# A change to a kernel

A Trainium2 kernel in raw Bass. Each change is traced through the code before it is run; then its result is given, and at the end why.

## The inputs

From the reference program:

~~~python
D_MODEL = 1024
BATCH = 1
SEQ = 1024
DEPTH = 1
DEC_BATCH = 1
DEC_SEQ = 64
PAST_LEN = 512
CHUNK = 64
Q_BLOCK = 128
H_FOX = 8
HD_FOX = 64
D_FOX = H_FOX * HD_FOX
D_CONV = 512
CONV_WIDTH = 31
CONV_STATE = CONV_WIDTH - 1
H_MEM = 4
HD_MEM = 128
D_MEM = H_MEM * HD_MEM
N_MEM = 256
N_BRANCH = 3
PEER_HEADS = 8
PEER_NKEYS = 128
PEER_N = PEER_NKEYS * PEER_NKEYS
PEER_DK = 256
PEER_TOPK = 16
PEER_TOK_BLOCK = 128
EPS = 1e-6
OFF_Q = 0
OFF_K = OFF_Q + D_FOX
OFF_V = OFF_K + D_FOX
OFF_F = OFF_V + D_FOX
OFF_GLU = OFF_F + H_FOX
OFF_MQ = OFF_GLU + 2 * D_CONV
OFF_G = OFF_MQ + D_MEM
IN_COLS = OFF_G + N_BRANCH * D_MODEL
kernel_name = 'fox_conformer_memory_peer_stream_step'
_drawn_inputs = setup_inputs
def setup_inputs(seed: int = 0) -> dict:
    key = jax.random.key(seed)
    ks = iter(jax.random.split(key, 40))
    def nrm(shape, scale):
        return jax.random.normal(next(ks), shape, jnp.float32) * scale
    def gain(shape):
        return 1.0 + nrm(shape, 0.05)
    L = DEPTH
    return {
        'x_prompt': nrm((BATCH, SEQ, D_MODEL), 1.0),
        'x_sample': nrm((DEC_BATCH, DEC_SEQ, D_MODEL), 1.0),
        'mem_prompt': nrm((BATCH, N_MEM, D_MODEL), 1.0),
        'cache_fox_k': nrm((L, DEC_BATCH, PAST_LEN, H_FOX, HD_FOX), 1.0),
        'cache_fox_v': nrm((L, DEC_BATCH, PAST_LEN, H_FOX, HD_FOX), 1.0),
        'cache_fox_logf': jax.nn.log_sigmoid(2.5 + nrm((L, DEC_BATCH, PAST_LEN, H_FOX), 0.5)),
        'cache_conv': nrm((L, DEC_BATCH, CONV_STATE, D_CONV), 0.5),
        'cache_mem_k': nrm((L, DEC_BATCH, N_MEM, H_MEM, HD_MEM), 1.0),
        'cache_mem_v': nrm((L, DEC_BATCH, N_MEM, H_MEM, HD_MEM), 1.0),
        'norm1_w': gain((L, D_MODEL)),
        'w_in': nrm((L, D_MODEL, IN_COLS), D_MODEL ** -0.5),
        'b_forget': 2.5 + nrm((L, H_FOX), 0.5),
        'fox_q_norm': gain((L, HD_FOX)),
        'fox_k_norm': gain((L, HD_FOX)),
        'w_fox_o': nrm((L, D_FOX, D_MODEL), D_FOX ** -0.5),
        'w_dw': nrm((L, CONV_WIDTH, D_CONV), CONV_WIDTH ** -0.5),
        'b_dw': nrm((L, D_CONV), 0.02),
        'conv_ln_w': gain((L, D_CONV)),
        'conv_ln_b': nrm((L, D_CONV), 0.02),
        'w_conv_o': nrm((L, D_CONV, D_MODEL), D_CONV ** -0.5),
        'mem_norm_w': gain((L, D_MODEL)),
        'w_mem_kv': nrm((L, D_MODEL, 2 * D_MEM), D_MODEL ** -0.5),
        'mem_q_norm': gain((L, HD_MEM)),
        'mem_k_norm': gain((L, HD_MEM)),
        'w_mem_o': nrm((L, D_MEM, D_MODEL), D_MEM ** -0.5),
        'w_out': nrm((L, D_MODEL, D_MODEL), D_MODEL ** -0.5),
        'norm2_w': gain((L, D_MODEL)),
        'peer_w_q': nrm((L, D_MODEL, PEER_HEADS * PEER_DK), D_MODEL ** -0.5),
        'peer_keys1': nrm((L, PEER_HEADS, PEER_NKEYS, PEER_DK // 2), (PEER_DK // 2) ** -0.5),
        'peer_keys2': nrm((L, PEER_HEADS, PEER_NKEYS, PEER_DK // 2), (PEER_DK // 2) ** -0.5),
        'peer_u': nrm((L, PEER_N, D_MODEL), D_MODEL ** -0.5),
        'peer_v': nrm((L, PEER_N, D_MODEL), 0.3),
    }
def setup_inputs(seed=0):
    import zlib
    import numpy as np
    out = dict(_drawn_inputs(seed))
    spreads = {}
    factors = {'cache_fox_logf': 21.532,
     'fox_q_norm': 4.113,
     'b_dw': 2.803,
     'conv_ln_b': 4.258,
     'mem_q_norm': 7.335}
    for name, (base, spread) in spreads.items():
        noise = np.random.default_rng([zlib.crc32(name.encode()), seed]).standard_normal(out[name].shape)
        drawn = base * np.exp(spread * noise) if base else spread * noise
        out[name] = __import__('jax').numpy.asarray(drawn.astype(out[name].dtype))
    for name, factor in factors.items():
        out[name] = (out[name] * factor).astype(out[name].dtype)
    return out
~~~

## The kernel

This version passes the check below. Parts that the changes do not touch are left out, as marked.

~~~python
from contextlib import ExitStack
import concourse.bass as bass
from concourse import mybir
F32 = mybir.dt.float32
F32R = mybir.dt.float32r
U32 = mybir.dt.uint32
ALU = mybir.AluOpType
ACT = mybir.ActivationFunctionType
AX = mybir.AxisListType.X
P = 128
D = 1024
KC = D // P
SEQ = 1024
NT = SEQ // P
SAM = 64
# ... lines 16 to 21 left out
DC = 512
CT = DC // P
CW = 31
HIST = CW - 1
# ... lines 26 to 33 left out
S0 = 1
BANK = 512
CONV_OUT = SEQ + HIST + SAM
class Chain:
    def __init__(self, eng, sem):
        self.eng, self.sem, self.n = eng, sem, 0
        self.taken = 0
    def step(self, ins):
        ins.then_inc(self.sem, 1)
        self.n = self.n + 1
        self.taken += 1
# ... lines 45 to 50 left out
class Phase:
# ... lines 52 to 59 left out
    def sb(self, name, shape, dt=F32):
        return self.stack.enter_context(self.nc.sbuf_tensor(f"{self.tag}_{name}", shape, dt, side=self.side))
    def banks(self, name, n):
        return self.stack.enter_context(self.nc.psum_tensor(f"{self.tag}_{name}_ps", [P, n, BANK], F32))
    def sem(self, name, start=S0):
        sem = self.nc.alloc_semaphore(name=f"{self.tag}_{name}")
        if start:
            self.started.append(sem)
        return sem
    def start(self):
        engines = (self.nc.sync, self.nc.gpsimd, self.nc.scalar, self.nc.tensor, self.nc.vector)
        for k, sem in enumerate(self.started):
            engines[k % len(engines)].sem_inc(sem, S0)
        self.nc.all_engine_barrier()
    def sems(self, name, n, start=S0):
        return [self.sem(f"{name}{i}", start) for i in range(n)]
class Lent:
    def __init__(self, nc, side):
        self.nc, self.side, self.stack = nc, side, ExitStack()
    def __enter__(self):
        return self
    def __exit__(self, *a):
        return self.stack.__exit__(*a)
    def sb(self, name, shape, dt=F32):
        return self.stack.enter_context(self.nc.sbuf_tensor(name, shape, dt, side=self.side))
V_NORM1, V_MEMNORM, V_LNW, V_LNB, V_BDW, V_ROWS = 0, 8, 16, 20, 24, 28
TILE_ROWS = [P] * NT + [SAM]
SPANS = ((0, BANK), (BANK, BANK), (SEQ, SAM))
IN_CHUNKS = ("v", "mk", "mv", "ga", "gb", "q", "k", "mq")
NORMS = {"mk": DM, "q": DF, "k": DF, "mq": DM}
TURN_LAG = 2
W0_BY_VECTOR = 2
WARM = 8
# ... lines 93 to 98 stand in the diff
CACHED_RING = 2
DECAY_ROWS = 4
SCORE_ROWS = DF + DECAY_ROWS
DECAY_STORES = 24
class Group:
    def __init__(self, chunk, at, j=0):
        self.chunk, self.at, self.j = chunk, at, j
        self.kind = ("norm" if chunk in NORMS else "copy" if chunk in ("v", "mv") else chunk)
        self.rows = P if chunk in ("mk", "mv") else TILE_ROWS[at] if self.kind in ("norm", "copy") else P
def front_groups():
    groups = []
    for name in IN_CHUNKS:
        if name in ("mk", "mv"):
            groups += [Group(name, at) for at in range(NMEM // P)]
        elif name == "ga":
            groups += [Group("f", at) for at in range(len(SPANS))]
            groups += [Group(half, at, j) for j in range(CT) for half in ("ga", "gb") for at in range(len(SPANS))]
        elif name == "gb":
            continue
        else:
            groups += [Group(name, at) for at in range(NT + 1)]
    for i, g in enumerate(groups):
        g.i = i
        before = groups[:i]
        g.norm = sum(o.kind == "norm" for o in before)
        g.by_act = sum(o.kind == "copy" for o in before)
        g.kept = sum(o.kind in ("copy", "ga", "gb") for o in before)
        g.keys = sum(o.chunk in ("mk", "k") for o in before)
        g.span = sum(o.kind == "gb" for o in before)
    return groups
def front(nc, io, scr, c, first_head):
    groups = front_groups()
# ... lines 131 to 135 left out
    with Phase(nc, "front") as p:
# ... lines 137 to 142 left out
        y = p.sb("x_and_conv_y", [P, 2, CONV_OUT])
        x = [y[:, b, 0:D] for b in range(2)]
        with nc.sbuf_tensor("front_mem_T_upper", [P, KC, NMEM], F32R) as mh, nc.sbuf_tensor("front_mem_T_lower", [P, KC, NMEM], F32R) as ml:
            pass
        aT = p.sb("conv_input_T", [P, CT, 2 * HIST + SEQ + SAM])
        taps = p.sb("conv_taps", [P, CT, CW])
# ... lines 149 to 155 left out
        stage, stage_low = p.sb("turned", [P, 2, CT, P]), p.sb("turned_lower", [P, CT, P])
        ssx, rx = p.sb("x_sum", [P, 2]), p.sb("x_root", [P, 2])
        bias = p.sb("forget_bias", [HF, 1])
        past = p.sb("past_logf", [P, PAST // P, HF])
        logf = p.sb("logf_rows", [P, NT + 1, HF])
        hist = p.sb("conv_hist", [P, CT, HIST])
        pC, pT = p.banks("products", NB), p.banks("turned", 4)
        cached = p.sb("cached_rows", [P, CACHED_RING, BANK])
        whole = (stage[:].rearrange("p a c t -> p (a c) t"), cached[:].rearrange("p r (k t) -> p (r k) t", t=P))
        logits, run = aT[0:HF, 2, 0:SEQ + SAM], aT[0:HF, 3, 0:SEQ + SAM]
        key_row = rows[0:HF].rearrange("p a n -> p (a n)")[:, 0:SEQ + SAM]
        junk = glu[:].rearrange("p a n -> p (a n)")
        ends = glu[0:HIST]
        zeros = junk[0:HF, 0:SEQ]
        past_T, suffix, ones = (kept[0:HF, k, :] for k in range(ROW_RING))
        minus = squares[0:HF, :]
        s_vec, s_dw, s_gain, s_past = p.sem("vectors_in_sbuf"), p.sem("taps_in_sbuf"), p.sem("gains_in_sbuf"), p.sem("past_in_sbuf")
        s_cache, s_bias = p.sems("cached_in_sbuf", CACHED_RING), p.sem("bias_in_sbuf")
        s_fw, s_fwh, s_fwl = p.sem("f_w_in_sbuf"), p.sem("f_w_upper"), p.sem("f_w_lower")
        s_zero, s_ident = p.sem("masks_zeroed"), p.sem("masks_made")
        s_cturn, s_const = p.sem("vectors_turned"), p.sem("constants_kept")
        s_x, s_table = p.sems("x_in_sbuf", 2), p.sem("root_table")
        s_ssx, s_rx, s_rxi, s_xn = (p.sem(n) for n in ("x_squares", "x_root", "x_scale", "x_normed"))
        s_xturn, s_xh, s_xl = p.sem("x_turned"), p.sem("x_upper"), p.sem("x_lower")
        s_raw, s_wh, s_wl = p.sems("w_in_sbuf", KC), p.sem("w_upper"), p.sem("w_lower")
        s_w0h, s_w0l = p.sem("first_w_upper"), p.sem("first_w_lower")
        s_wu, s_whole, s_wout = p.sem("w_upper_by_act"), p.sem("x_T_whole"), p.sems("x_T_stored", X_RING)
        s_group = p.sem("group_done")
        s_kept, s_kout = p.sem("rows_kept"), p.sems("rows_stored", ROW_RING)
        s_sq, s_ss, s_rs, s_ri, s_scaled, s_norm = (p.sem(n) for n in ("squares", "sums", "roots", "scales", "scaled", "normed"))
        s_nout = p.sems("normed_stored", ROW_RING)
        s_turn, s_turnk, s_tout = p.sem("turned"), p.sem("turned_kept"), p.sems("turned_stored", 2)
        s_low = p.sem("turned_lower")
        s_a = p.sem("conv_input")
        s_fgt, s_dec, s_abs, s_exp, s_log, s_logf = (p.sem(n) for n in ("forget_logits", "decay_step", "decay_abs", "decay_exp", "decay_log", "logf"))
        s_pturn, s_lturn, s_lrows, s_pkey, s_krow, s_decout = (p.sem(n) for n in (
# ... lines 192 to 197 stand in the diff
        x_p = io["x_prompt"][0].rearrange("(t p) d -> t p d", p=P)
        by_rows = lambda name: io[name].rearrange("l b (t p) h d -> (l b t) p (h d)", p=P)
        sample_rows = lambda name: io[name][0, 0].rearrange("t h d -> t (h d)")
        mem_k, mem_v = by_rows("mem_k_prompt"), by_rows("mem_v_prompt")
        k_p, v_p = by_rows("fox_k_prompt"), by_rows("fox_v_prompt")
        k_s, v_s = sample_rows("fox_k_sample"), sample_rows("fox_v_sample")
        def rows_of(xi):
            return TILE_ROWS[xi] if xi <= NT else P
        def turned_x(xi, part):
            if xi <= NT:
                return (xh if part == "upper" else xl)[:, :, xi * P:xi * P + TILE_ROWS[xi]]
            return (mh if part == "upper" else ml)[:, :, (xi - NT - 1) * P:(xi - NT) * P]
        def turned_of(ti):
            return ti % 4 if ti >= MEMS + CACHED else 2 * (ti % 2)
        def turned_before(ti):
            return max([o + 1 for o in range(ti) if turned_of(o) == turned_of(ti)], default=0)
        def lower_of(ti):
            if ti % 2 == 0:
                return stage_low
            return (cached[:, 0, :] if ti >= MEMS + CACHED else y[:, 1, 0:BANK]).rearrange("p (h t) -> p h t", t=P)
        def stored(r, m):
            return sum(g.chunk in ("k", "mk") and g.norm % ROW_RING == r for g in norm_groups[:m])
        def pool_pieces(ci, k):
            return KC * ci + k + 1 - W0_BY_VECTOR if ci else min(k + 1, KC - W0_BY_VECTOR)
        norm_groups = [g for g in groups if g.kind == "norm"]
        turn_index = {g.i: (g.norm if g.chunk == "mk" else CACHED + g.norm) for g in norm_groups}
        in_parts = [MEMS + i for i in range(PAST // P)] + [turn_index[g.i] for g in norm_groups if g.chunk in ("q", "k")]
        def parts_until(ti):
            return sum(o < ti for o in in_parts)
        def turned_stores(ti, b):
            return sum(64 if o in in_parts else 32 for o in range(b, ti, 2))
        def whole_stores(r):
            return 16 * sum(xi % X_RING == r for xi in range(NT + 1))
        p.start()
        with nc.Block() as block:
            @block.sync
            def _(sp):
                def load_w(ci):
                    name = IN_CHUNKS[ci]
                    if ci:
                        sp.wait_ge(s_wl, S0 + pool_pieces(ci - 1, KC - 1))
# ... lines 239 to 283 left out
                def store_conv(j):
                    sp.wait_ge(s_y, S0 + j + 1)
# ... lines 286 to 298 left out
                def store_past():
# ... lines 300 to 302 left out
                    for k in range(2):
# ... lines 304 to 306 left out
                        for at, n in SPANS:
# ... lines 308 to 327 left out
                for g in groups:
                    ci = IN_CHUNKS.index(g.chunk) if g.kind != "f" else 0
                    if g.i == (first[g.chunk] if ci > 1 else W2_LOADED) and 0 < ci + (ci < 1) < len(IN_CHUNKS) - 1:
                        load_w(ci + (1 if ci else 2))
# ... lines 332 to 350 left out
                        store_turned(MEMS + i, scr["kT"][:, 0:DF, SEQ + i * P:SEQ + (i + 1) * P], P,
                                     scr["kT"][:, DF:2 * DF, SEQ + i * P:SEQ + (i + 1) * P])
                    elif PAST // P <= i < CACHED:
                        j = i - PAST // P
                        store_turned(MEMS + i, scr["mkT"][1, :, :, j * P:(j + 1) * P], P)
                    if 0 <= i + 1 < CACHED - CACHED_RING + 1:
                        sp.wait_ge(s_turn, S0 + MEMS + i + 2)
                        if i + 1 + CACHED_RING < CACHED:
                            load_cached(i + 1 + CACHED_RING)
                    if (g.chunk, g.j, g.at) == ("gb", 0, 2):
                        store_decay()
                    if (g.chunk, g.at) == ("mq", 5):
                        load_first()
                for g in norm_groups[-TURN_LAG - 1:]:
                    store_norm_turned(g)
                store_conv(CT - 1)
                sp.wait_ge(s_decout, S0 + 16 * DECAY_STORES)
                sp.wait_ge(s_endout, S0 + 32)
                for b in range(2):
                    sp.wait_ge(s_yout[b], S0 + 16 * CT // 2)
                for b in range(ROW_RING):
                    sp.wait_ge(s_nout[b], S0 + 16 * stored(b, len(norm_groups)))
                    sp.wait_ge(s_kout[b], S0 + 16 * sum(g.kind == "copy" and g.by_act % ROW_RING == b for g in groups))
                for b in range(2):
                    sp.wait_ge(s_tout[b], S0 + turned_stores(CACHED + len(norm_groups), b))
                sp.wait_ge(s_first, S0 + 16 * HEAD_LOADS)
            @block.gpsimd
            def _(pool):
                pool.memset(c.ident[:], 0.0).then_inc(s_zero, 1)
                pool.memset(c.causal[:], 0.0).then_inc(s_zero, 1)
                pool.wait_ge(s_zero, S0 + 2)
                pool.affine_select(out=c.ident[:], in_=c.ident[:], compare_op=ALU.not_equal, fill=1.0, base=0,
# ... lines 383 to 388 stand in the diff
                        pool.wait_ge(s_group, S0 + last[IN_CHUNKS[ci - 2]] + 1)
                    for k in range(KC if ci else KC - W0_BY_VECTOR):
                        if ci < UPPER_BY_ACT:
                            pool.wait_ge(s_raw[k], S0 + 16 * (ci + 1))
                            pool.tensor_copy(wh[b][:, k, :], raw[:, k, :]).then_inc(s_wh, 1)
                            pool.wait_ge(s_wh, S0 + pool_pieces(ci, k))
# ... lines 395 to 400 stand in the diff
                        pool.wait_ge(s_fwh, S0 + 1)
                        pool.tensor_tensor(fl[:], fw[:], fh[:].bitcast(F32), ALU.subtract).then_inc(s_fwl, 1)
                        for xi in range(NT + 1):
                            n = TILE_ROWS[xi]
                            pool.wait_ge(s_xl, S0 + xi + 1)
                            if xi >= X_RING:
                                pool.wait_ge(s_wout[xi % X_RING], S0 + 16 * (xi // X_RING))
                            pool.tensor_tensor(whole[xi % X_RING][:, :, 0:n], turned_x(xi, "upper").bitcast(F32), turned_x(xi, "lower").bitcast(F32),
                                               ALU.add).then_inc(s_whole, 1)
            @block.tensor
            def _(pe):
                pe.wait_ge(s_ident, S0 + 1)
                pe.wait_ge(s_vec, S0 + 16 * 5)
                pe.transpose(pC[:, 1, 0:V_ROWS], rows[0:V_ROWS, 0, 0:P], c.ident[0:V_ROWS, 0:V_ROWS]).then_inc(s_cturn, 1)
                def turn_x(xi):
                    n = rows_of(xi)
                    pe.wait_ge(s_xn, S0 + xi + 1)
                    if xi >= 2:
                        pe.wait_ge(s_xl, S0 + xi - 1)
                    for k in range(KC):
                        ins = pe.transpose(pT[:, 2 * (xi % 2) + k // 4, k % 4 * P:k % 4 * P + n], x[xi % 2][0:n, k * P:(k + 1) * P], c.ident[0:n, 0:n])
                    ins.then_inc(s_xturn, 1)
                def bank_free(i):
                    if i < NB:
                        return
                    o = groups[i - NB]
                    if o.kind == "norm":
                        pe.wait_ge(s_scaled, S0 + o.norm + 1)
                    elif o.kind == "f":
                        pe.wait_ge(s_fgt, S0 + o.at + 1)
                    else:
                        pe.wait_ge(s_kept, S0 + o.kept + 1)
                def group(g):
                    ci = IN_CHUNKS.index(g.chunk) if g.kind != "f" else 0
                    b, bank = ci % 2, g.i % NB
# ... lines 436 to 440 left out
                    for k in range(KC):
                        if g.i == first[g.chunk] and g.kind != "f":
                            if ci == 0 and k >= KC - W0_BY_VECTOR:
                                pe.wait_ge(s_w0l, S0 + k + 1 - (KC - W0_BY_VECTOR))
                            else:
                                pe.wait_ge(s_wl, S0 + pool_pieces(ci, k))
                        for m, (xpart, part) in enumerate((("upper", "upper"), ("upper", "lower"), ("lower", "upper"))):
                            xs = xh if xpart == "upper" else xl
                            if g.kind in ("ga", "gb", "f"):
                                t0, n = SPANS[g.at]
# ... lines 451 to 460 left out
                def turn_norm(g):
# ... lines 462 to 469 left out
                    for h in range(CT):
# ... lines 471 to 473 left out
                def turn_cached(i):
# ... lines 475 to 478 left out
                    for h in range(CT):
# ... lines 480 to 489 left out
                for j in range(CT):
                    pe.transpose(pC[:, 2, j * CW:(j + 1) * CW], rows[0:CW, 1, j * P:(j + 1) * P], c.ident[0:CW, 0:CW])
                    ins = pe.transpose(pC[:, 3, j * HIST:(j + 1) * HIST], rows[0:HIST, 2, j * P:(j + 1) * P], c.ident[0:HIST, 0:HIST])
                ins.then_inc(s_cturn, 1)
                for g in groups:
# ... lines 495 to 516 left out
                    if g.i == first["q"]:
                        pe.wait_ge(s_a, S0 + len(SPANS) * CT)
                        pe.wait_ge(s_pkey, S0 + 1)
                        pe.wait_ge(s_lrows, S0 + 1)
                        for e, at in enumerate((HIST + SEQ - HIST, 2 * HIST + SEQ + SAM - HIST)):
                            for j in range(CT):
                                ins = pe.transpose(pT[0:HIST, 1 + 2 * e, j * P:(j + 1) * P], aT[:, j, at:at + HIST], c.ident[:])
                        ins.then_inc(s_eturn, 1)
# ... lines 525 to 527 left out
            def _(act):
# ... lines 529 to 535 left out
                def upper(xi):
# ... lines 537 to 543 left out
                    for k in range(KC):
                        ins = act.activation(turned_x(xi, "upper")[:, k, :], pT[:, 2 * (xi % 2) + k // 4, k % 4 * P:k % 4 * P + n], ACT.Copy,
                                             scale=c.vec[:, v0 + k:v0 + k + 1])
# ... lines 547 to 549 left out
                def take(g):
# ... lines 551 to 567 left out
                    elif g.kind == "ga":
                        t0, n = SPANS[g.at]
# ... lines 570 to 572 left out
                        act.activation(aT[:, g.j, at:at + n], pC[:, bank, 0:n], ACT.Copy).then_inc(s_kept, 1)
                    elif g.kind == "gb":
                        _, n = SPANS[g.at]
                        if g.span == 0:
                            act.wait_ge(s_krow, S0 + 1)
                        if g.span >= 2:
                            act.wait_ge(s_a, S0 + g.span - 1)
# ... lines 580 to 585 left out
                def upper_w(ci, pieces):
                    act.wait_ge(s_group, S0 + last[IN_CHUNKS[ci - 2]] + 1)
                    for k in pieces:
                        act.wait_ge(s_raw[k], S0 + 16 * (ci + 1))
                        act.activation(wh[ci % 2][:, k, :], raw[:, k, :], ACT.Copy).then_inc(s_wu, 1)
# ... lines 591 to 599 left out
                for at, name, n in ((V_NORM1, "norm1_w", 8), (V_MEMNORM, "mem_norm_w", 8), (V_LNW, "conv_ln_w", 4),
                                    (V_LNB, "conv_ln_b", 4), (V_BDW, "b_dw", 4)):
                    act.dma_start(rows[at:at + n, 0, 0:P], io[name][0].rearrange("(n p) -> n p", p=P)).then_inc(s_vec, 16)
                act.dma_start(rows[0:CW, 1, :], io["w_dw"][0]).then_inc(s_dw, 16)
# ... lines 604 to 613 left out
                for g in groups:
# ... lines 615 to 622 left out
                    for chunk, ci in (("v", 2), ("mv", 3), ("f", 4), ("ga", 5)):
                        if g.i == last[chunk]:
                            upper_w(ci, range(KC))
# ... lines 626 to 630 left out
            def _(dve):
                dve.memset(c.eps[:], EPS).then_inc(s_const, 1)
                dve.wait_ge(s_cturn, S0 + 1)
                dve.tensor_copy(c.vec[:], pC[:, 1, 0:V_ROWS]).then_inc(s_const, 1)
                def norm_x(xi):
# ... lines 636 to 639 left out
                    dve.tensor_scalar(x[b][0:n, :], x[b][0:n, :], rx[0:n, b:b + 1], None, ALU.mult).then_inc(s_xn, 1)
                def lower(xi):
# ... lines 642 to 644 left out
                    for k in range(KC):
                        ins = dve.scalar_tensor_tensor(turned_x(xi, "lower")[:, k, :], pT[:, 2 * (xi % 2) + k // 4, k % 4 * P:k % 4 * P + n],
                                                       c.vec[:, v0 + k:v0 + k + 1], turned_x(xi, "upper")[:, k, :].bitcast(F32), ALU.mult, ALU.subtract)
# ... lines 648 to 650 left out
                def take_sums(g):
# ... lines 652 to 654 left out
                    dve.tensor_reduce(sums[0:g.rows, m % 2, 0:H], squares[0:g.rows, :].rearrange("p (h d) -> p h d", d=head), AX, ALU.add).then_inc(s_ss, 1)
                def take_rows(g):
# ... lines 657 to 669 left out
                    dve.tensor_tensor(heads(r), heads(pC[0:g.rows, bank, :]), sums[0:g.rows, m % 2, 0:H].unsqueeze(2).broadcast_to([g.rows, H, head]),
                                      ALU.mult).then_inc(s_scaled, 1)
                    if g.chunk in gains:
                        dve.wait_ge(s_scaled, S0 + m + 1)
                        dve.tensor_tensor(heads(r), heads(r), gains[g.chunk][0:g.rows, :].unsqueeze(1).broadcast_to([g.rows, H, head]), ALU.mult)\
                           .then_inc(s_norm, 1)
                def take(g):
# ... lines 677 to 679 left out
                    elif g.kind == "f":
                        t0, n = SPANS[g.at]
                        dve.wait_ge(s_group, S0 + g.i + 1)
                        dve.tensor_scalar(logits[:, t0:t0 + n], pC[0:HF, g.i % NB, 0:n], bias[:, 0:1], None, ALU.add).then_inc(s_fgt, 1)
                    elif g.kind == "gb":
                        t0, n = SPANS[g.at]
                        at = 2 * HIST + SEQ if g.at == 2 else HIST + t0
                        dve.wait_ge(s_kept, S0 + g.kept + 1)
                        dve.tensor_tensor(aT[:, g.j, at:at + n], aT[:, g.j, at:at + n], glu[:, g.span % 2, 0:n], ALU.mult).then_inc(s_a, 1)
                s = Chain(dve, s_dec)
                def lower_turned(ti, n, gain=None):
# ... lines 691 to 696 left out
                    else:
                        dve.scalar_tensor_tensor(lower_of(ti)[:, :, 0:n], src, gain, stage[:, ti % 2, :, 0:n], ALU.mult, ALU.subtract).then_inc(s_low, 1)
                def past_keys():
# ... lines 700 to 704 left out
                    s.step(dve.memset(minus, -1.0))
                    s.link(dve.tensor_copy(past_T, pT[0:HF, 1, :][:, ::-1]))
                    s.link(dve.tensor_tensor_scan(suffix, past_T, zeros[:, 0:PAST], 0.0, ALU.add, ALU.add))
                    s.link(dve.tensor_tensor(suffix, suffix, past_T, ALU.subtract))
                    s.link(dve.tensor_scalar(past_T, suffix[:, ::-1], -1.0, None, ALU.mult))
                    s.link(dve.tensor_copy(suffix.bitcast(F32R), past_T))
                    dve.tensor_tensor(past_T, past_T, suffix, ALU.subtract).then_inc(s_pkey, 1)
                def decay():
                    dve.wait_ge(s_fgt, S0 + len(SPANS))
                    for r in range(MEMS):
                        dve.wait_ge(s_nout[r], S0 + 16)
                    dve.wait_ge(s_turn, S0 + MEMS)
                    s.link(dve.tensor_scalar(run, logits, -1.0, None, ALU.mult))
                    dve.tensor_tensor(run, run, logits, ALU.max).then_inc(s_abs, 1)
                    dve.wait_ge(s_log, S0 + 1)
                    dve.scalar_tensor_tensor(logits, logits, 0.0, run, ALU.min, ALU.subtract).then_inc(s_logf, 1)
                    dve.wait_ge(s_logf, S0 + 1)
                    s.step(dve.tensor_tensor_scan(run[:, 0:SEQ], logits[:, 0:SEQ], zeros, 0.0, ALU.add, ALU.add))
                    s.link(dve.tensor_tensor_scan(run[:, SEQ:], logits[:, SEQ:], zeros[:, 0:SAM], 0.0, ALU.add, ALU.add))
                    s.link(dve.tensor_copy(key_row.bitcast(F32R), run))
                    s.link(dve.tensor_tensor(run, run, key_row, ALU.subtract))
                    dve.sem_inc(s_krow, 1)
                def logf_rows():
                    dve.wait_ge(s_lturn, S0 + 1)
                    s.step(dve.tensor_copy(logf[:, 0:NT, :], pT[:, 3, 0:NT * HF].rearrange("p (t h) -> p t h", h=HF)))
                    s.wait()
                    dve.tensor_copy(logf[0:SAM, NT, :], pT[0:SAM, 3, NT * HF:(NT + 1) * HF]).then_inc(s_lrows, 1)
                def conv_ends():
                    dve.wait_ge(s_eturn, S0 + 1)
                    s.step(dve.tensor_copy(ends[:, 0, :], pT[0:HIST, 1, :]))
                    s.wait()
                    dve.tensor_copy(ends[:, 1, :], pT[0:HIST, 3, :]).then_inc(s_ends, 1)
# ... lines 737 to 742 stand in the diff
                    if n == CW:
                        dve.wait_ge(s_tout[1], S0 + turned_stores(MEMS + PAST // P, 1))
                    if k == 0:
# ... lines 746 to 752 stand in the diff
                        ins.then_inc(s_y, 1)
                        t.taken += 1
# ... lines 755 to 761 stand in the diff
                    shorts = sum(o.i > first["ga"] and o.kind in ("ga", "gb") and o.at == 2 for o in groups[:g.i + 1])
                    norms = sum(o.kind == "norm" and o.i > first["ga"] for o in groups[:g.i])
                    us = PE_START + PE_GROUP * longs + PE_SHORT * shorts - CONV_START - TAKE * norms
                    return max(0, int(us / TAP))
                def ends_of_conv_input(js):
                    s.step(dve.memset(aT[:, js, 0:HIST], 0.0))
                    s.step(dve.tensor_copy(aT[:, js, HIST + SEQ:2 * HIST + SEQ], hist[:, js, :]))
                norm_x(0)
                norm_x(1)
                lower(0)
                for k in range(KC - W0_BY_VECTOR, KC):
                    dve.wait_ge(s_raw[k], S0 + 16)
                    dve.tensor_copy(wh[0][:, k, :], raw[:, k, :]).then_inc(s_w0h, 1)
                    dve.wait_ge(s_w0h, S0 + k + 1 - (KC - W0_BY_VECTOR))
                    dve.tensor_tensor(wl[0][:, k, :], raw[:, k, :], wh[0][:, k, :].bitcast(F32), ALU.subtract).then_inc(s_w0l, 1)
                lower(1)
                dve.wait_ge(s_cturn, S0 + 2)
                dve.tensor_copy(taps[:], pC[:, 2, 0:CT * CW].rearrange("p (j k) -> p j k", j=CT)).then_inc(s_const, 1)
                dve.tensor_copy(hist[:], pC[:, 3, 0:CT * HIST].rearrange("p (j k) -> p j k", j=CT)).then_inc(s_const, 1)
                for xi in range(2, XS):
                    lower(xi)
                dve.wait_ge(s_const, S0 + 4)
                dve.wait_ge(s_gain, S0 + 80)
                for name in ("q", "mq"):
                    s.step(dve.tensor_scalar(gain_T[name][:], gain_T[name][:], float(NORMS[name]) ** -0.5, None, ALU.mult))
                for g in groups[first["mk"]:last["mk"] + 1]:
                    take(g)
                past_keys()
                dve.wait_ge(s_bias, S0 + 16)
                for g in groups[first["f"]:last["f"] + 1]:
                    take(g)
                decay()
                dve.wait_ge(s_group, S0 + last["mv"] + 1)
                ends_of_conv_input(slice(0, 2))
                for i in range(PAST // P):
                    lower_turned(MEMS + i, P)
                for g in groups[first["gb"]:first["gb"] + len(SPANS)]:
                    take(g)
                logf_rows()
                s.wait()
                for g in groups[first["gb"] + len(SPANS):]:
                    if g.kind == "gb":
                        taps_until(taps_by(g))
                        if (g.j, g.at) == (1, 0):
                            dve.wait_ge(s_decout, S0 + 16 * DECAY_STORES)
                            ends_of_conv_input(slice(2, CT))
                            s.wait()
                        take(g)
                    elif g.kind == "norm":
                        o = groups[g.i - TURN_LAG - 1]
                        taps_until(taps_by(g))
                        if g.i == first["q"] + 1:
                            conv_ends()
                        take_sums(g)
                        taps_until(t.taken + 1)
# ... lines 817 to 823 stand in the diff
    sp.dma_start(qT[:], scr["qT"][h, 0:2 * DF, 0:SEQ + SAM]).then_inc(sem, 16)
    for k in range(2):
        sp.dma_start(kT[k * DF:(k + 1) * DF, :], scr["kT"][h, 0:DF, 0:SEQ + PAST + SAM]).then_inc(sem, 16)
    sp.dma_start(q2[0:SCORE_ROWS, :], scr["qT"][h, DF:DF + SCORE_ROWS, 0:SEQ + SAM]).then_inc(sem, 16)
    sp.dma_start(k2[0:SCORE_ROWS, :], scr["kT"][h, DF:DF + SCORE_ROWS, 0:SEQ + PAST + SAM]).then_inc(sem, 16)
FOX_UNITS, MEM_UNITS = HF * (NT + 1), HM * (NT + 1)
UNITS = FOX_UNITS + MEM_UNITS
PROBS = 4
COLUMNS = 8
FOX_AHEAD, MEM_AHEAD = 3, 4
class Unit:
    def __init__(self, n):
        self.n, self.head, self.tile = n, n // (NT + 1), n % (NT + 1)
        self.fox = n < FOX_UNITS
        self.h = self.head if self.fox else self.head - HF
        self.b = self.head % 2
        self.rows = TILE_ROWS[self.tile]
        self.q_at = self.tile * P
        sample = self.tile == SAMPLE
        if self.fox:
            self.k_at, self.keys = (SEQ, PAST + SAM) if sample else (0, (self.tile + 1) * P)
            self.blocks = [(NT + j, P) for j in range(PAST // P)] + [(NT + PAST // P, SAM)] if sample else [(j, P) for j in range(self.tile + 1)]
        else:
            self.k_at, self.keys = NMEM * sample, NMEM
            self.blocks = [(NMEM // P * sample + j, P) for j in range(NMEM // P)]
        self.part = 2 if sample else self.tile // 4
        self.span = 3 * self.head + self.part
        self.col = 0 if sample else self.tile % 4 * P
        self.groups = [self.blocks[i:i + 4] for i in range(0, len(self.blocks), 4)]
        self.first, self.last = self.tile in (0, 4, SAMPLE), self.tile in (3, 7, SAMPLE)
        self.by_pool = not self.fox or self.tile % 2 == 1
class Span:
    def __init__(self, units):
# ... lines 857 to 874 left out
        before = units[:u.n]
# ... lines 876 to 911 left out
def attention(nc, io, scr, c, late):
# ... lines 913 to 915 left out
    with Phase(nc, "attn") as p:
# ... lines 917 to 934 left out
        with nc.Block() as block:
# ... lines 936 to 976 left out
            def _(pool):
                for u in units:
                    if u.by_pool:
                        k = u.col_at
                        pool.wait_ge(s_inv, S0 + u.n + 1)
                        pool.tensor_scalar(rows_of(u), rows_of(u), inv[0:u.rows, k:k + 1], None, ALU.mult).then_inc(s_by_pool, 1)
# ... lines 983 to 1066 left out
            def _(dve):
                def maxes(u):
# ... lines 1069 to 1071 left out
                    if u.fox:
                        own = scores_of(u)[:, u.keys - u.rows:u.keys]
                        dve.tensor_tensor(own, own, c.causal[0:u.rows, 0:u.rows], ALU.add).then_inc(s_masked, 1)
# ... lines 1075 to 1084 left out
                def out(s):
                    dve.wait_ge(s_sums, S0 + s.n + 1)
                    if s.fox:
# ... lines 1088 to 1094 left out
                        dve.tensor_tensor(foxT[mine, s.h // 2, s.at + first:s.at + s.cols], O[odd, s.n % 2, first:s.cols], half[odd, 0:s.cols - first],
                                          ALU.add).then_inc(s_o, 1)
# ... lines 1097 to 1152 left out
class OpeningBuffers:
    def __init__(self, nc, lent):
# ... lines 1155 to 1157 left out
        self.y, self.yn = self.gated[0][:].rearrange("p (j t) -> p j t", j=CT), self.gated[1]
        with Lent(nc, "right") as first:
            one = lambda name, shape: first.sb(f"open_{name}", shape)
            self.convT, self.gates, self.m = one("conv_T", [P, CT, P]), one("gates", [P, GATES]), one("merged", [P, D])
# ... lines 1162 to 1245 left out
def opening(nc, io, scr, c, L, p, banks):
# ... lines 1247 to 1278 left out
    conv_rows += [w_mem[:, 3, k * BANK:(k + 1) * BANK].rearrange("p (j t) -> p j t", j=CT) for k in range(2)]
# ... lines 1280 to 1409 left out
    def tensor(pe, ahead):
# ... lines 1411 to 1494 left out
        def turn_conv(u):
# ... lines 1496 to 1498 left out
            for j in range(CT):
# ... lines 1500 to 1512 left out
        for j in range(CT):
# ... lines 1514 to 1578 left out
    def scalar(act, ahead):
# ... lines 1580 to 1607 left out
        def silu_conv(u):
            rows = unit(u)[2]
            act.wait_ge(s_ynT, S0 + u - NT + 2)
            for k in range(BK):
                ins = act.activation(conv_rows[u % CONV_RING][:, k, 0:rows], pS[:, 0, k * P:k * P + rows], ACT.Silu,
                                     scale=c.vec[:, V_LNW + k:V_LNW + k + 1], bias=c.vec[:, V_LNB + k:V_LNB + k + 1])
# ... lines 1614 to 1629 left out
        for k in range(BK):
            ins = act.activation(O.convT[:, k, :], pYT[:, k * P:(k + 1) * P], ACT.Silu,
                                 scale=c.vec[:, V_LNW + k:V_LNW + k + 1], bias=c.vec[:, V_LNB + k:V_LNB + k + 1])
# ... lines 1633 to 1706 left out
    def vector(dve, ahead):
# ... lines 1708 to 1710 left out
        def route(R, piece):
# ... lines 1712 to 1733 left out
            elif piece == 5:
                s.wait()
                s.step(dve.tensor_copy(topf[:], topi[:]))
                s.step(dve.tensor_tensor(pairs(cand), top[:, 0, :].unsqueeze(2).broadcast_to([P, TOPK, TOPK]),
                                         top[:, 1, :].unsqueeze(1).broadcast_to([P, TOPK, TOPK]), ALU.add))
# ... lines 1739 to 1746 left out
            elif piece == 8:
# ... lines 1748 to 1750 left out
                dve.tensor_scalar(L.ebias[:], best[:, 0:1], -1.0, None, ALU.mult).then_inc(s_eb, 1)
# ... lines 1752 to 1765 left out
            elif piece == 13:
                s.wait()
                hot4 = hot[:].rearrange("p (s j a) -> p s j a", s=2, a=TOPK)
                s.step(dve.tensor_tensor(hot4, hot4, topf[:].unsqueeze(2).broadcast_to([P, 2, TOPK, TOPK]), ALU.mult))
            elif piece == 14:
                s.wait()
                s.step(dve.tensor_reduce(pick[:], pairs(hot[:]), AX, ALU.add))
            elif piece == 15:
# ... lines 1774 to 1776 left out
                dve.scalar_tensor_tensor(idx[:, a, :], pick[:, 0:TOPK], float(NK), pick[:, TOPK:], ALU.mult, ALU.add).then_inc(s_done, 1)
                assert s.taken == ROUTE * (R + 1), s.taken
        def gate(R):
# ... lines 1780 to 1782 left out
            dve.tensor_scalar(g[:, R % HEADS_AHEAD, :], L.ex[:], L.einv[:, 0:1], None, ALU.mult).then_inc(s_gate, 1)
        def gated(br):
            for h in range(2):
# ... lines 1786 to 1789 left out
                dve.tensor_tensor(gate_of if br else dst, produced(br, h), gate_of, ALU.mult).then_inc(s_used, 1)
                dve.wait_ge(s_used, S0 + 2 * br + h + 1)
                if br:
                    sums.link(dve.tensor_tensor(dst, dst, gate_of, ALU.add))
        def dot(n):
# ... lines 1795 to 1797 left out
            dve.tensor_tensor_reduce(row[:], row[:], h2_rows, 1.0, 0.0, ALU.mult, ALU.add, dots[:, n % COLS:n % COLS + 1]).then_inc(s_dot, 1)
        def weights(G):
# ... lines 1800 to 1806 left out
            dve.tensor_tensor(wt[:, cols], gl[:, cols], g[:, H % HEADS_AHEAD, j:j + GROUP], ALU.mult).then_inc(s_wt, 1)
        def vector_sum(m):
# ... lines 1809 to 1814 left out
            dve.scalar_tensor_tensor(rows_summed(m)[:], O.v[b][:], wt[:, m % COLS:m % COLS + 1], rows_summed(m)[:], ALU.mult, ALU.add).then_inc(s_vsum, 1)
# ... lines 1816 to 1822 left out
        def norm_conv(u):
# ... lines 1824 to 1827 left out
            dve.tensor_scalar(conv_rows[u % CONV_RING][0:rows, :, :], pQ[0:rows, 0, :].rearrange("p (j t) -> p j t", j=CT), L.mv[0:rows, 0:1], L.rstd[0:rows, 0:1],
                              ALU.subtract, ALU.mult).then_inc(s_yn, 1)
        def gated_unit(u, h):
# ... lines 1831 to 1834 left out
            dve.tensor_tensor(row, pH[0:rows, h, :], row, ALU.mult).then_inc(s_mult, 1)
            if u >= NT:
                dve.wait_ge(s_mult, S0 + g + 1)
                dve.wait_ge(s_mold[u % 2], S0 + 16 * ((u - NT) // 2 + 1))
                dve.tensor_tensor(row, row, merged_before[u % 2][0:rows, h * BANK:(h + 1) * BANK], ALU.add).then_inc(s_add, 1)
# ... lines 1840 to 1846 left out
        dve.tensor_scalar(O.yn[:], pY[:], L.mv[:, 0:1], L.rstd[:, 0:1], ALU.subtract, ALU.mult).then_inc(s_yn, 1)
# ... lines 1848 to 1853 left out
        dve.tensor_tensor(x2[:], pH[:].rearrange("p a n -> p (a n)"), x2[:], ALU.add).then_inc(s_x2, 1)
# ... lines 1855 to 1858 left out
        dve.scalar_tensor_tensor(h2[:], x2[:], L.inv[:, 0:1], O.gain[:], ALU.mult, ALU.mult).then_inc(s_h2, 1)
# ... lines 1860 to 1913 left out
def experts(nc, io, scr, c, L, p, banks, done):
# ... lines 1915 to 1932 left out
    s_x2, s_y, s_yout, s_tile = (p.sem(n) for n in ("x2_summed", "y_rows", "y_stored", "tile_sum"))
# ... lines 1934 to 1940 left out
    def sync(sp):
# ... lines 1942 to 1956 left out
        for t in range(1, NE):
            load_merged(t + 1)
            sp.wait_ge(s_y, S0 + t)
# ... lines 1960 to 1962 left out
        sp.wait_ge(s_y, S0 + NE)
        sp.dma_start(y_p[NE - 1], summed(NE - 1)[:]).then_inc(s_yout, 16)
        sp.wait_ge(s_y, S0 + NE + 1)
# ... lines 1966 to 2110 left out
    def scalar(act):
# ... lines 2112 to 2151 left out
        def keep_sum(t):
            act.wait_ge(s_sum, S0 + tensor_sums(tile_end(t)))
            act.wait_ge(s_y, S0 + t)
# ... lines 2155 to 2199 left out
    def vector(dve):
        dve.tensor_tensor(twins[:], c.ident[:, 0:SAM], c.ident[:, SAM:P], ALU.add).then_inc(s_twins, 1)
# ... lines 2202 to 2204 left out
        def route(R, piece):
# ... lines 2206 to 2223 left out
            elif piece == 5:
                s.wait()
                s.step(dve.tensor_copy(topf[:], topi[:]))
                s.step(dve.tensor_tensor(pairs(cand), top[:, 0, :].unsqueeze(2).broadcast_to([P, TOPK, TOPK]),
                                         top[:, 1, :].unsqueeze(1).broadcast_to([P, TOPK, TOPK]), ALU.add))
# ... lines 2229 to 2236 left out
            elif piece == 8:
# ... lines 2238 to 2240 left out
                dve.tensor_scalar(ebias[:], best[:, 0:1], -1.0, None, ALU.mult).then_inc(s_eb, 1)
# ... lines 2242 to 2255 left out
            elif piece == 13:
                s.wait()
                hot4 = hot[:].rearrange("p (s j a) -> p s j a", s=2, a=TOPK)
                s.step(dve.tensor_tensor(hot4, hot4, topf[:].unsqueeze(2).broadcast_to([P, 2, TOPK, TOPK]), ALU.mult))
            elif piece == 14:
                s.wait()
                s.step(dve.tensor_reduce(pick[:], pairs(hot[:]), AX, ALU.add))
            elif piece == 15:
# ... lines 2264 to 2268 left out
                dve.scalar_tensor_tensor(idx[:, a, :], pick[:, 0:TOPK], float(NK), pick[:, TOPK:], ALU.mult, ALU.add).then_inc(s_done, 1)
                assert s.taken == ROUTE * (R + 1), s.taken
# ... lines 2271 to 2277 left out
        def gate(R):
# ... lines 2279 to 2282 left out
            dve.tensor_scalar(g[:, a, :], ex[:], einv[:, 0:1], None, ALU.mult).then_inc(s_gate, 1)
# ... lines 2284 to 2286 left out
        def residual(t):
            dve.wait_ge(s_x[t % 2], S0 + 16 * (t // 2 + 1 + (t == LAST)))
            dve.wait_ge(s_outp, S0 + t + 1)
            dve.tensor_tensor(summed(t)[:], chain_banks(t)[:].rearrange("p a n -> p (a n)"), summed(t)[:], ALU.add).then_inc(s_x2, 1)
        def normed(t):
# ... lines 2292 to 2295 left out
            dve.scalar_tensor_tensor(h2[:], summed(t)[:], inv[:, 0:1], gain[:], ALU.mult, ALU.mult).then_inc(s_h2, 1)
# ... lines 2297 to 2305 left out
        def total(t):
# ... lines 2307 to 2313 left out
            dve.tensor_tensor(summed(t)[0:rows, :], rows_sum, summed(t)[0:rows, :], ALU.add).then_inc(s_y, 1)
        def dot(n):
            dve.wait_ge(s_u[n % U_RING], 16 * ((n - AHEAD_ROWS) // U_RING + 1))
            dve.tensor_tensor_reduce(u[n % U_RING][:], u[n % U_RING][:], h2_rows, 1.0, 0.0, ALU.mult, ALU.add,
                                     dots[:, n % COLS:n % COLS + 1]).then_inc(s_dot, 1)
        def vector_sum(m):
# ... lines 2320 to 2326 left out
            dve.scalar_tensor_tensor(summed(t)[:], v[m % V_RING][:], wt[:, k:k + 1], summed(t)[:], ALU.mult, ALU.add).then_inc(s_vsum, 1)
        def weights(G):
# ... lines 2329 to 2337 left out
            dve.tensor_tensor(wt[:, cols], gl[:, cols], gates, ALU.mult).then_inc(s_wt, 1)
# ... lines 2339 to 2407 left out
def build(nc, io):
    scr = {name: nc.dram_tensor(f"scr_{name}", shape, F32).ap() for name, shape in (
        ("qT", (HF, 2 * DF + DECAY_ROWS, TOK)), ("kT", (HF, 2 * DF + DECAY_ROWS, PAST + TOK)),
        ("mqT", (HM, DM, TOK)), ("mkT", (2, HM, DM, NMEM)), ("xT", (NT + 1, P, KC, P)),
        ("y", (CT, P, CONV_OUT)), ("m", (NT + 1, P, D)))}
    with ExitStack() as stack:
        c = Constants()
        c.ident = stack.enter_context(nc.sbuf_tensor("identity", [P, P], F32))
        c.vec = stack.enter_context(nc.sbuf_tensor("feature_vectors", [P, V_ROWS], F32))
# ... lines 2417 to 2445 left out
~~~

## The check

Each version is built for the chip and then run in the instruction-level simulator with its race detector on. The run must end, and the outputs must be finite and agree with the reference within bounds. A version can fail by a data race, a semaphore race, a deadlock, NaN or inf, wrong values, a read of memory that it has not written, or a refusal by the build. The simulator fills memory that was never written with NaN and refuses most reads of bytes that still belong to an earlier tile.

## Change 1, to the kernel above

~~~diff
--- before.py
+++ after.py
@@ -93,6 +93,7 @@
 Y_STORES = (("q", 0), ("q", 5), ("mq", 0))
 ENDS_STORED = ("q", 2)
 W2_LOADED = 6
+POOL_TAPS, POOL_TAPS_AFTER = 10, 6
 UPPER_BY_ACT = 2
 X_RING = 2
 PE_START, PE_GROUP, PE_SHORT, CONV_START, TAP, TAKE = 113.0, 5.6, 1.6, 139.0, 1.5, 1.9
@@ -192,6 +193,8 @@
             "past_turned", "logf_turned", "logf_rows", "past_keys", "key_row", "decay_stored"))
         s_first = p.sem("first_head_in_sbuf")
         s_eturn, s_ends, s_endout = p.sem("ends_turned"), p.sem("ends_kept"), p.sem("ends_stored")
+        pool_sum = aT[:, 0, 0:CONV_OUT]
+        s_ptap = p.sem("conv_tap_by_pool")
         s_tap, s_y, s_yout = p.sem("conv_tap"), p.sem("conv_done"), p.sems("conv_stored", 2)
         CACHED = PAST // P + MEMS
         mem_x = io["mem_prompt"][0].rearrange("(t p) d -> t p d", p=P)
@@ -383,6 +386,18 @@
                                    pattern=[[-1, P]], channel_multiplier=1).then_inc(s_ident, 1)
                 pool.affine_select(out=c.causal[:], in_=c.causal[:], compare_op=ALU.is_ge, fill=MASKED, base=0,
                                    pattern=[[-1, P]], channel_multiplier=1).then_inc(s_ident, 1)
+                def last_taps():
+                    j = CT - 1
+                    pool.wait_ge(s_a, S0 + len(SPANS) * CT)
+                    pool.wait_ge(s_y, S0 + 1)
+                    pool.wait_ge(s_eturn, S0 + 1)
+                    for k in range(1, POOL_TAPS + 1):
+                        if k == 1:
+                            ins = pool.tensor_scalar(pool_sum, aT[:, j, k:k + CONV_OUT], taps[:, j, k:k + 1], c.vec[:, V_BDW + j:V_BDW + j + 1], ALU.mult, ALU.add)
+                        else:
+                            pool.wait_ge(s_ptap, S0 + k - 1)
+                            ins = pool.scalar_tensor_tensor(pool_sum, aT[:, j, k:k + CONV_OUT], taps[:, j, k:k + 1], pool_sum, ALU.mult, ALU.add)
+                        ins.then_inc(s_ptap, 1)
                 for ci in range(len(IN_CHUNKS)):
                     b = ci % 2
                     if ci >= 2:
@@ -395,6 +410,8 @@
                         else:
                             pool.wait_ge(s_wu, S0 + KC * (ci - UPPER_BY_ACT) + k + 1)
                         pool.tensor_tensor(wl[b][:, k, :], raw[:, k, :], wh[b][:, k, :].bitcast(F32), ALU.subtract).then_inc(s_wl, 1)
+                    if ci == POOL_TAPS_AFTER:
+                        last_taps()
                     if ci == 1:
                         pool.wait_ge(s_fw, S0 + 16)
                         pool.tensor_copy(fh[:], fw[:]).then_inc(s_fwh, 1)
@@ -737,6 +754,8 @@
                 t = Chain(dve, s_tap)
                 def tap(n):
                     j, k = n // CW, n % CW
+                    if j == CT - 1 and k:
+                        k += POOL_TAPS
                     a, yj = aT[:, j, :], y[:, j % 2, :]
                     if n:
                         t.wait()
@@ -746,7 +765,11 @@
                         dve.wait_ge(s_a, S0 + len(SPANS) * (j + 1))
                         if j >= 2:
                             dve.wait_ge(s_yout[j % 2], S0 + 16 * (j // 2))
-                        ins = dve.tensor_scalar(yj, a[:, 0:CONV_OUT], taps[:, j, 0:1], c.vec[:, V_BDW + j:V_BDW + j + 1], ALU.mult, ALU.add)
+                        if j == CT - 1:
+                            dve.wait_ge(s_ptap, S0 + POOL_TAPS)
+                            ins = dve.scalar_tensor_tensor(yj, a[:, 0:CONV_OUT], taps[:, j, 0:1], pool_sum, ALU.mult, ALU.add)
+                        else:
+                            ins = dve.tensor_scalar(yj, a[:, 0:CONV_OUT], taps[:, j, 0:1], c.vec[:, V_BDW + j:V_BDW + j + 1], ALU.mult, ALU.add)
                     else:
                         ins = dve.scalar_tensor_tensor(yj, a[:, k:k + CONV_OUT], taps[:, j, k:k + 1], yj, ALU.mult, ALU.add)
                     if k == CW - 1:
@@ -755,7 +778,7 @@
                     else:
                         t.step(ins)
                 def taps_until(n):
-                    for k in range(t.taken, min(n, CT * CW)):
+                    for k in range(t.taken, min(n, CT * CW - POOL_TAPS)):
                         tap(k)
                 def taps_by(g):
                     longs = sum(o.i > first["ga"] and (o.kind not in ("ga", "gb") or o.at < 2) for o in groups[:g.i + 1])
@@ -817,7 +840,7 @@
                         if o.chunk in ("q", "k"):
                             lower_turned(turn_index[o.i], o.rows, gain_T["q"][:, 0:1] if o.chunk == "q" else None)
                         take_rows(g)
-                taps_until(CT * CW)
+                taps_until(CT * CW - POOL_TAPS)
 HEAD_LOADS = 5
 def load_head(sp, scr, head, h, sem):
     qT, kT, q2, k2 = head
~~~

### Trace

1. The hunks in order.
- Constants: `POOL_TAPS, POOL_TAPS_AFTER = 10, 6`.
- Names: `pool_sum = aT[:, 0, 0:CONV_OUT]`, a view with no new space, and semaphore `s_ptap`.
- GpSimd: `last_taps()` is defined. It reads `aT[:, 3, ...]`, `taps` and `c.vec`, writes `pool_sum`, waits on `s_a`, `s_y`, `s_eturn` and `s_ptap`, and increments `s_ptap`.
- GpSimd loop: `last_taps()` is called after the eight pieces of ci = 6.
- VectorE `tap`: for j = 3 and k > 0, k grows by 10.
- VectorE `tap`, k = 0: j = 3 waits on `s_ptap` and adds `pool_sum` in place of the bias.
- `taps_until`: the cap becomes 4*31 - 10 = 114, in the helper and in the last call.

2. Does every convolution tap appear exactly once? For j = 0..2, n = 0..92 maps as before.
- n = 93 gives k = 0. n = 94 gives k = 11. n = 113 gives 113 % 31 = 20, then k = 30.
- GpSimd runs `range(1, 11)`, that is k = 1..10. Its k = 1 instruction adds the bias `c.vec[:, V_BDW + 3]`, and VectorE's k = 0 adds `pool_sum`.
- The sum therefore has taps 0..30 and one bias. k = 30 equals `CW - 1`, so `s_y` gets its fourth increment at n = 113, the last trip. `store_conv(CT - 1)` is satisfied.

3. Are the shapes in bounds? CONV_OUT = 1024 + 30 + 64 = 1118, and an `aT` row has 60 + 1024 + 64 = 1148 elements. GpSimd's last slice ends at 10 + 1118 = 1128, and VectorE's ends at 30 + 1118 = 1148. Both fit the row.

4. Can `pool_sum` overwrite row 0 of `aT` while it is still needed? Once it is complete, its readers are VectorE's j = 0 taps and the PE transposes of the ends.
- The j = 0 taps end with n = 30, which increments `s_y`. Each tap is issued after `t.wait()` on its predecessor, so `s_y` at S0 + 1 covers taps 0..29 as well.
- The PE reads `aT[:, j, at:at + HIST]` for both ends, and the last transpose carries `.then_inc(s_eturn, 1)`. The Trainium skill's TensorE page states that matmuls, of which a transpose is one, complete in program order, so that one increment covers all eight.
- `last_taps` waits for both `s_y` at S0 + 1 and `s_eturn` at S0 + 1. The overwrite of row 0 comes after both.

5. Is row 3 complete when GpSimd reads it? `s_a` at S0 + 12 covers all 3*4 products of VectorE, each issued after ScalarE's `s_kept`.
- The zero edge and the history come from `ends_of_conv_input(slice(2, CT))`. VectorE follows it with `s.wait()` before `take(g)` of (1, 0), so later `s_a` increments come after those writes.
- Row 3 earlier held `run`. The wait `dve.wait_ge(s_decout, S0 + 16 * DECAY_STORES)` precedes the overwrite.
- `taps` and `c.vec` are guarded by `dve.wait_ge(s_const, S0 + 4)` on VectorE, well before the twelve `s_a` increments. GpSimd's `s_a` wait carries that order.

6. GpSimd's own chain. k = 1 writes without a chain wait. k = 2 waits for S0 + 1, a middle trip k = 6 for S0 + 5, and k = 10 for S0 + 9. Only this engine increments `s_ptap`, and each trip waits for the previous one. VectorE then waits for S0 + 10, the final count, so its read of `pool_sum` follows the last write. No later write to those bytes is printed in this phase.

7. Could VectorE and GpSimd wait on each other? The point where VectorE first runs n = 93 decides this.
- At the last "k" group, longs = 15 + 18 = 33, shorts = 8 and norms = 17, so us = 113 + 184.8 + 12.8 - 139 - 32.3 = 139.3, or 92 taps. `taps_until(t.taken + 1)` makes it 93, so n = 92 is done and j = 2 is complete.
- At the first "mq" group, us = 143.0, or 95 taps, so n = 93 is issued there and waits for `s_ptap`.
- GpSimd needs the twelve `s_a`, the first `s_y` and `s_eturn`. At the last "gb", us = 70.8, or 47 taps, so all 31 taps of j = 0 are issued by then. `s_eturn` comes from the PE's first "q" group.
- GpSimd's earlier waits for ci = 6 are on the "gb" groups and on the ScalarE pieces of the "k" weights. None needs a VectorE instruction beyond the "mq" stall. The wait order is acyclic here.

8. Does holding GpSimd before ci = 7 starve "mq"? `load_w(7)` waits for `pool_pieces(6, 7)`, incremented before `last_taps`. GpSimd then does the "mq" lower parts after ten taps. The PE's "mq" groups wait on `s_wl`, while VectorE's stall at the first "mq" needs no "mq" product, since `taps_until` stands before `take_sums(g)`. This costs time only.

9. The y buffer. j = 3 writes `y[:, 1, :]` after `s_yout[1]` at S0 + 16, the store of j = 1. `store_conv(1)` needs `s_y` at 2; at ("q", 5) us = 94.9 gives 63 taps, past n = 61. The extra `s_ptap` wait follows the unchanged `s_yout` wait and releases nothing early.

10. Are the GpSimd operands legal? All are fp32 in SBUF on partitions 0..127, with no PSUM. `tensor_scalar` takes two fp32 [P, 1] scalars; the attention phase already runs `pool.tensor_scalar` with a [P, 1] scalar `inv`. The Trainium skill does not say whether GpSimd accepts `scalar_tensor_tensor`, which no other printed GpSimd line uses. That leaves a risk of refusal which the printed lines cannot remove. VectorE's new form matches its existing one.

11. Weighing. The riskiest new access is GpSimd's write of `aT[:, 0, 0:CONV_OUT]` over a live row, closed by `pool.wait_ge(s_y, S0 + 1)` together with `pool.wait_ge(s_eturn, S0 + 1)`. Tap coverage, the counts and the wait graph hold. The remaining doubt is the legality of the GpSimd instruction. The forecast is a pass.

Verdict before the run: it passes the check (chance of passing: 73 in 100).

### Result

The version was refused by the build.

~~~text
ValueError: I-724: Engine Pool is invalid for TensorScalarPtr instruction. Must be DVE. A scalar_tensor_tensor runs only on the Vector engine (DVE), and the compiler refuses the program. Use nc.vector.scalar_tensor_tensor
  line 2444, in build: front(nc, io, scr, c, first_head)
  line 380, in front: @block.gpsimd
  line 414, in _: last_taps()
  line 399, in last_taps: ins = pool.scalar_tensor_tensor(pool_sum, aT[:, j, k:k + CONV_OUT], taps[:, j, k:k + 1], pool_sum, ALU.mult, ALU.add)
~~~

## Trying a fix

Step 10 already named this risk: the build refuses I-724, the `pool.scalar_tensor_tensor` at line 399, from `last_taps()` at line 414, because it runs only on VectorE. The repair splits that rejected call into a product and a sum, with row 1 of `aT` as scratch once `s_y` reaches S0 + 2.

~~~diff
--- before.py
+++ after.py
@@ -194,5 +194,5 @@
         s_first = p.sem("first_head_in_sbuf")
         s_eturn, s_ends, s_endout = p.sem("ends_turned"), p.sem("ends_kept"), p.sem("ends_stored")
-        pool_sum = aT[:, 0, 0:CONV_OUT]
+        pool_sum, pool_term = (aT[:, k, 0:CONV_OUT] for k in range(2))
         s_ptap = p.sem("conv_tap_by_pool")
         s_tap, s_y, s_yout = p.sem("conv_tap"), p.sem("conv_done"), p.sems("conv_stored", 2)
@@ -390,5 +390,5 @@
                     j = CT - 1
                     pool.wait_ge(s_a, S0 + len(SPANS) * CT)
-                    pool.wait_ge(s_y, S0 + 1)
+                    pool.wait_ge(s_y, S0 + 2)
                     pool.wait_ge(s_eturn, S0 + 1)
                     for k in range(1, POOL_TAPS + 1):
@@ -396,6 +396,8 @@
                             ins = pool.tensor_scalar(pool_sum, aT[:, j, k:k + CONV_OUT], taps[:, j, k:k + 1], c.vec[:, V_BDW + j:V_BDW + j + 1], ALU.mult, ALU.add)
                         else:
-                            pool.wait_ge(s_ptap, S0 + k - 1)
-                            ins = pool.scalar_tensor_tensor(pool_sum, aT[:, j, k:k + CONV_OUT], taps[:, j, k:k + 1], pool_sum, ALU.mult, ALU.add)
+                            pool.wait_ge(s_ptap, S0 + 2 * k - 3)
+                            pool.tensor_scalar(pool_term, aT[:, j, k:k + CONV_OUT], taps[:, j, k:k + 1], None, ALU.mult).then_inc(s_ptap, 1)
+                            pool.wait_ge(s_ptap, S0 + 2 * k - 2)
+                            ins = pool.tensor_tensor(pool_sum, pool_sum, pool_term, ALU.add)
                         ins.then_inc(s_ptap, 1)
                 for ci in range(len(IN_CHUNKS)):
@@ -767,5 +769,5 @@
                             dve.wait_ge(s_yout[j % 2], S0 + 16 * (j // 2))
                         if j == CT - 1:
-                            dve.wait_ge(s_ptap, S0 + POOL_TAPS)
+                            dve.wait_ge(s_ptap, S0 + 2 * POOL_TAPS - 1)
                             ins = dve.scalar_tensor_tensor(yj, a[:, 0:CONV_OUT], taps[:, j, 0:1], pool_sum, ALU.mult, ALU.add)
                         else:
~~~

GpSimd now issues only `tensor_scalar` and `tensor_tensor`, both used elsewhere on it. The chain ends at 1 + 2 * 9 = 19, which VectorE awaits. Row 1 is dead after the second `s_y` and `s_eturn`; VectorE reaches n = 61 without `s_ptap`, so no cycle appears. No space is added. The remaining risks are an unprinted use of row 1 and the `tensor_scalar` with two pointer scalars, though the builder had passed it. Chance of passing: 86 in 100.

The patched version passed the check.

The run confirms that the build accepts the split form and that its counts and waits pass; it was not run on a chip. The patch cures the fault for the check, and all ten taps stay on GpSimd. It adds nine instructions. The forecast's "GpSimd now issues only" holds inside `last_taps()`; elsewhere `pool` also issues `memset`, `affine_select` and `tensor_copy`. No run tested the `s_y` count alone.

## Why change 1 failed

The deciding rule comes from the build's message: the engine that issues an instruction must be one that accepts that operation, whatever its addresses, counts and waits. Before the change every tap was issued by `dve`, which accepts the fused multiply and add, so these lines were safe. VectorE's own fused read of `pool_sum` stays legal.

On a chip. The build refuses this version, so no program exists and nothing reaches a chip.

The trace in hindsight. Step 11 went wrong. Step 10 named the right instruction and saw that no other printed GpSimd line uses it. Step 11 then left that as residual doubt and forecast a pass at 73, as if an unconfirmed operation were probably legal.

The precedent cited, `pool.tensor_scalar` in the attention phase, bears only on the operation of the k = 1 form, and it passes one [P, 1] scalar where k = 1 passes two. The printed code held stronger evidence: every `scalar_tensor_tensor` printed from the passing kernel is issued by `dve`, while the printed `pool` lines issue only `memset`, `affine_select`, `tensor_copy`, `tensor_scalar` and `tensor_tensor`. That pattern did not prove the rule, but it should have put a refusal first.

Steps 2, 3, 7 and 9 hold in their recounts: 114 capped taps, the slice ends 1128 and 1148, and the 92, 95, 47 and 63. The patched version passed, so the check finds no second fault in the lines that it keeps; the wait of change 1 for `s_y` at S0 + 1 was never run.

To carry over. When a change gives an operation to another engine, check that this engine accepts that very instruction; a legal `tensor_scalar` or `tensor_tensor` on GpSimd does not vouch for `scalar_tensor_tensor` there.
